# A transformer layer with mixed attention heads and a gated convolutional FFN

A Trainium2 kernel in Tile, and a series of changes to it. Each change is traced through the code, then its result is given.

The kernel projects queries, keys and values, runs attention over two kinds of heads, then does the output projection with a norm and a gated FFN whose up and down products use seven block products each. Most products are built by `mm3` from high and low halves on TensorE, while ScalarE, VectorE and GpSimd split operands, and ScalarE and VectorE evacuate PSUM. `weave` runs the generator `dense_work` (projection and the first output steps) between the units of `attention`; afterwards `Pipeline` loads, prepares and multiplies a list of steps and pops deferred `chores` between them. `Slots` hands out 2 KiB-per-partition SBUF tiles and `Banks` rotates over PSUM pools. Tile orders conflicting accesses by the order of the code, so a DRAM block is only good if the code that writes it comes before the code that reads it.

## The inputs

The reference program's inputs, by name, type and shape:

~~~text
x: float32 [1, 2048, 1024]
w_in: float32 [1, 1024, 3080]
b_forget: float32 [1, 8]
rel_bias: float32 [1, 8, 257]
w_out: float32 [1, 1024, 1024]
ln1_g: float32 [1, 1024]
ln1_b: float32 [1, 1024]
w_up: float32 [1, 1024, 5632]
conv_w: float32 [1, 3, 5632]
conv_b: float32 [1, 5632]
w_down: float32 [1, 2816, 1024]
ln2_g: float32 [1, 1024]
ln2_b: float32 [1, 1024]
~~~

## The kernel

This version passes the check below. Parts that the changes do not touch are left out, as marked.

~~~python
import collections
import itertools
from contextlib import ExitStack
import concourse.bass as bass
import concourse.tile as tile
from concourse import mybir
from concourse._compat import with_exitstack
from concourse.masks import make_identity
F32 = mybir.dt.float32
F32R = mybir.dt.float32r
BF16 = mybir.dt.bfloat16
AF = mybir.ActivationFunctionType
ALU = mybir.AluOpType
AX = mybir.AxisListType
PSUM = bass.MemoryType.PSUM
DRAM = bass.MemoryType.DRAM
P = 128
S = 2048
D = 1024
KT = D // P
HD = 64
NP = 8
CH = 512
HS = S // 2
NCH = S // CH
TQ = CH // P
D_FF = 2816
NF = D_FF // P
BAND = 640
MROW = 96
ALPHA = 2.0 ** 0.25
EPS = 1e-5
SCALE = HD ** -0.5
NEG = -1e30
LOWEST = -3e38
PT = 3
RATE1, RATE2 = 1.2, 0.78
KV, NKB, NSUM = 5, 7, 4
DLY_E = 8
VAT = (1, 1)
WFREE = 8
LAG_P = 3
HP = 1
LAG_S = 4
LAG_R = 14
UNIT = 1.0
UNITB = 1.0
DACC, YB = 3, 1
SLOTS_A, SLOTS_B = 54, 46
HELD = 8
UP_ORDER = (1, 6, 7, 5, 2, 3, 4)
UP_SUMS = {6: ((1, 0),), 7: ((2, 1),), 5: ((1, 1), (3, 2)), 2: ((0, 0),), 3: ((1, 1),), 4: ((2, 2),)}
ADD, SUB = ALU.add, ALU.subtract
DOWN = {
    1: ((0, 0), (1, 1), ADD, (0, 0), (1, 1), ADD, ((1, 1, ADD), (0, 0, ADD))),
    2: ((1, 0), (1, 1), ADD, (0, 0), None, None, ((1, 0, ADD), (1, 1, SUB))),
    3: ((0, 0), None, None, (0, 1), (1, 1), SUB, ((0, 1, ADD), (1, 1, ADD))),
    4: ((1, 1), None, None, (1, 0), (0, 0), SUB, ((0, 0, ADD), (1, 0, ADD))),
    5: ((0, 0), (0, 1), ADD, (1, 1), None, None, ((0, 0, SUB), (0, 1, ADD))),
    6: ((1, 0), (0, 0), SUB, (0, 0), (0, 1), ADD, ((1, 1, ADD),)),
    7: ((0, 1), (1, 1), SUB, (1, 0), (1, 1), ADD, ((0, 0, ADD),)),
}
DOWN_ORDER = (
# ... lines 64 to 68 left out
    ((7,), (), ((1, 0), (1, 1)), ((0, 1), (1, 1))),
)
AHEAD_L, AHEAD_P, RESERVE = 5, 2, 16
DLY_V, DLY_R, DLY_Z = 24, 16, 16
TURN = 2
BIAS = 3
UPFIX = 0
GELUS = 2
YT, YK = 0.6, 0.44
FPOS = 5, 6, 7, 8
OLEAD = 8
XPOS = 8, 5, 3, 1
def f32(ap):
    return ap.bitcast(F32)
@with_exitstack
def hymba_layer(
    ctx: ExitStack,
    tc: tile.TileContext,
    x: bass.AP,
    xT: bass.AP,
    w_qk: bass.AP,
    w_v: bass.AP,
    w_f: bass.AP,
# ... lines 92 to 94 left out
    w_out: bass.AP,
    ln1: bass.AP,
    w_up: bass.AP,
    conv: bass.AP,
# ... lines 99 to 101 left out
):
    nc = tc.nc
    def tl(pool, shape, dt, tag, bufs=None):
        return pool.tile(shape, dt, tag=tag, name=tag, bufs=bufs)
    consts = ctx.enter_context(tc.tile_pool(name="consts", bufs=1))
    dram = ctx.enter_context(tc.tile_pool(name="dram", bufs=1, space=DRAM))
# ... lines 108 to 150 left out
    nc.vector.tensor_copy(sel, sel_f)
    qh_d = tl(dram, [NP, P, S], F32, "qh_d")
    ql_d = tl(dram, [NP, P, S], F32, "ql_d")
    kh_d = tl(dram, [NP, P, S], F32, "kh_d")
    kl_d = tl(dram, [NP, P, S], F32, "kl_d")
    v_d = tl(dram, [2 * NP, P, S // P, P], F32, "v_d")
    cum_d = tl(dram, [8, 2, S], F32, "cum_d")
    sum_d = tl(dram, [NP, NCH, 2, CH], F32, "sum_d")
    rec_d = tl(dram, [NP, NCH, 2, 2, CH], F32, "rec_d")
    y_d = tl(dram, [NP, P, S], F32, "y_d")
    x1_d = tl(dram, [S, D], F32, "x1_d")
    h_d = tl(dram, [NF, P, S], F32, "h_d")
    x1t_d = tl(dram, [NCH, KT, P, CH], F32, "x1t_d")
    halo = tl(consts, [P, 2, NF, 2], F32, "halo")
    cw = tl(consts, [P, 2, NF, 4], F32, "cw")
    nc.sync.dma_start(cw, conv)
    def split(hi, lo, src, hi_eng, lo_eng):
        if hi_eng is nc.scalar:
            nc.scalar.activation(hi, src, AF.Copy)
        else:
            hi_eng.tensor_copy(hi, src)
        lo_eng.tensor_tensor(lo, src, f32(hi), op=ALU.subtract)
    def mm3(acc, wh, wl, mh, ml, first, last):
        nc.tensor.matmul(acc, wh, mh, start=first, stop=False)
        nc.tensor.matmul(acc, wh, ml, start=False, stop=False)
        nc.tensor.matmul(acc, wl, mh, start=False, stop=last)
    class Slots:
        def __init__(self):
            self.now, self.free, self.held = 0, [], {}
        def add(self, pool, n):
            self.free += [(0, (pool, f"slot{i}")) for i in range(n)]
        def get(self, dt=F32):
            self.now += 1
            pool, tag = slot = self.free.pop(0)[1]
            tile = tl(pool, [P, CH], dt, tag)
            self.held[id(tile)] = slot, tile
            return tile
        def put(self, *tiles, delay=0):
            self.free += [(self.now + delay, self.held.pop(id(t))[0]) for t in tiles]
            self.free.sort(key=lambda x: x[0])
    class Banks:
        def __init__(self):
            self.pools, self.n = [], 0
        def add(self, pool, n):
            self.pools += [pool] * n
            self.n = 0
        def get(self):
            self.n += 1
            return tl(self.pools[(self.n - 1) % len(self.pools)], [P, CH], F32, "acc")
    class Choice:
        def __init__(self):
            self.dve = self.pool = 0.0
        def spend(self, dve):
            self.dve += dve
        def fixed(self, eng):
            if eng is nc.vector:
                self.dve += 0.6
            else:
                self.pool += 1.23
            return eng
        def engine(self):
            if self.dve + 0.6 <= self.pool + 1.23 + BIAS:
                self.dve += 0.6
                return nc.vector
            self.pool += 1.23
            return nc.gpsimd
        def tick(self, t):
            self.dve, self.pool = max(0.0, self.dve - t), max(0.0, self.pool - t)
    choice = Choice()
    def load_weights(src, mem):
        raws = [mem.get() for _ in range(2)]
        for n in range(2):
            half = f32(raws[n]).rearrange("p (k m) -> p k m", m=P)
            nc.sync.dma_start(half, src[:, KT // 2 * n : KT // 2 * (n + 1)])
        return raws
    def split_weights(raws, mem):
        ws = []
        for raw in raws:
            ws.append((mem.get(F32R), mem.get(F32R)))
            split(*ws[-1], f32(raw), nc.scalar, nc.gpsimd)
            mem.put(raw)
        return ws
    def weights(src, mem):
        return split_weights(load_weights(src, mem), mem)
    def part(ws, k):
        ks = slice(k % (KT // 2) * P, (k % (KT // 2) + 1) * P)
        return [w[:, ks] for w in ws[k // (KT // 2)]]
    def run_all(work):
        for _ in work:
            pass
    class Stream:
        def __init__(self, work):
            self.work, self.length = work, 0.0
        def step(self):
            t = next(self.work, None)
            self.length += t or 0.0
            return t is not None
    def weave(a, dense, rate):
        done, start = 0.0, dense.length
        for unit in a:
            done += unit
            while dense.length - start < done * rate and dense.step():
                pass
    def projection(mem, banks, state):
        xs = {}
        def load_tokens(c):
            for k in range(KT):
                raw = mem.get()
                nc.sync.dma_start(raw, xT[:, k, c * CH : (c + 1) * CH])
                xs[k, c] = mem.get(F32R), mem.get(F32R)
                split(*xs[k, c], raw, nc.scalar, nc.vector)
                mem.put(raw)
        def gates(c, f):
# ... lines 264 to 277 left out
            nc.vector.tensor_scalar(z, z, 0.0, None, op0=ALU.min)
            before = state.get("cum", 0.0)
            nc.vector.tensor_tensor_scan(u, l, z, before, op0=ALU.add, op1=ALU.subtract)
            end = tl(consts, [8, 1], F32, f"cum_end{c % 2}")
            nc.vector.tensor_copy(end, u[:, CH - 1 : CH])
            state["cum"] = end
            ch, cl = e.bitcast(F32R), l.bitcast(F32R)
            split(ch, cl, u, nc.vector, nc.vector)
            nc.sync.dma_start(cum_d[:, 0, c * CH : (c + 1) * CH], e)
            nc.sync.dma_start(cum_d[:, 1, c * CH : (c + 1) * CH], l)
            mem.put(*tiles, delay=16)
        def value_weights(g):
            ws = []
            for k in range(0, KT, 1 if g == 0 else 2):
                raw, hi, lo = mem.get(), mem.get(F32R), mem.get(F32R)
                if g == 0:
                    n = 264
                    nc.sync.dma_start(raw[:, :256], w_v[g, :, k])
                    nc.sync.dma_start(raw[:, 256:n], w_f[:, k])
                    ws.append((hi[:, :n], lo[:, :n]))
                else:
                    n = CH
                    nc.sync.dma_start(raw.rearrange("p (k d) -> p k d", k=2), w_v[g, :, k : k + 2])
                    ws += [(hi[:, :256], lo[:, :256]), (hi[:, 256:], lo[:, 256:])]
                split(hi[:, :n], lo[:, :n], raw[:, :n], nc.scalar, nc.gpsimd)
                mem.put(raw)
                held.extend((hi, lo))
            return ws
        ahead = weights(w_qk[0, 0], mem)
        for half in range(2):
            chunks = range(half * HS // CH, (half + 1) * HS // CH)
            if half == 0:
                for c in chunks:
                    load_tokens(c)
            for g in range(4):
                for p in (2 * g, 2 * g + 1):
                    for j, (hd, ld) in enumerate(((qh_d, ql_d), (kh_d, kl_d))):
                        ws = ahead or weights(w_qk[p, j], mem)
                        if (p % 2, j) == VAT:
                            held = []
                            vs = value_weights(g)
                        ahead = None
                        if len(mem.free) >= WFREE + (20 if (p % 2, j) < VAT else 0):
                            ahead = weights(w_qk[(2 * p + j + 1) // 2 % NP, (j + 1) % 2], mem)
                        for c in chunks:
                            acc = banks.get()
                            for k in range(KT):
                                mm3(acc, *part(ws, k), *xs[k, c], k == 0, k == KT - 1)
                                yield 0.65
                            hi, lo = mem.get(F32R), mem.get(F32R)
                            sc = SCALE if j == 0 else 1.0
                            nc.scalar.activation(hi, acc, AF.Copy, scale=sc)
                            nc.vector.scalar_tensor_tensor(
                                lo, acc, sc, f32(hi), op0=ALU.mult, op1=ALU.subtract
                            )
                            nc.sync.dma_start(hd[p, :, c * CH : (c + 1) * CH], f32(hi))
                            nc.sync.dma_start(ld[p, :, c * CH : (c + 1) * CH], f32(lo))
                            mem.put(hi, lo, delay=DLY_E)
                        mem.put(*sum(ws, ()))
                nv = 264 if g == 0 else 256
                for c in chunks:
                    if g == 0:
                        f = tl(small, [P, TQ, 8], F32, "f", 2)
                    for t in range(TQ):
                        o = slice(t * P, t * P + P)
                        acc = banks.get()
                        for k in range(KT):
                            mm3(acc[:, :nv], *(x[:, o] for x in xs[k, c]), *vs[k], k == 0, k == KT - 1)
                            yield 0.33
                        if g == 0:
                            nc.vector.tensor_copy(f[:, t], acc[:, 256:264])
                        tile = mem.get(F32R)
                        vt = tile.rearrange("p (h d) -> p h d", d=P)
                        src = acc[:, :256].rearrange("p (h d) -> p h d", d=HD)
                        nc.scalar.activation(vt[:, :, :HD], src, AF.Copy)
                        nc.vector.tensor_tensor(vt[:, :, HD:], src, f32(vt[:, :, :HD]), op=ALU.subtract)
                        nc.sync.dma_start(
                            v_d[4 * g : 4 * g + 4, :, TQ * c + t, :].rearrange("h p d -> p h d"), f32(vt)
                        )
                        mem.put(tile, delay=DLY_E)
                    if g == 0:
                        gates(c, f)
                    if g == 3:
                        mem.put(*(x for k in range(KT) for x in xs[k, c]))
                        if half == 0:
                            load_tokens(c + 2)
                mem.put(*held)
                state["groups"] += 1
        mem.put(*sum(ahead or [], ()))
    def attention_pools(st):
        side = "right"
        def pool(name, bufs, space=bass.MemoryType.SB):
            return st.enter_context(tc.tile_pool(name=name, bufs=bufs, space=space, side=side))
        yp, pp, sm, qp = pool("a_y", 1), pool("a_p", 3), pool("a_sm", 4), pool("a_q", 2)
        kv, cst = pool("a_kv", KV), pool("a_cst", 1)
        ps = pool("a_ps", 2, PSUM), pool("a_pt", 2, PSUM), pool("a_py", YB, PSUM)
        KB = []
        for n in range(NKB):
            t = tl(cst, [P, CH], F32R, f"kb{n}")
            nc.gpsimd.memset(f32(t[HD:P]), 0.0)
            nc.gpsimd.memset(f32(t[MROW : MROW + 1]), 1.0)
            KB.append(t)
        QB = []
        for n in range(2):
            t = tl(cst, [P, CH], F32R, f"qb{n}")
            nc.vector.memset(f32(t[HD:P]), 0.0)
            nc.vector.memset(f32(t[HD : HD + 2]), 1.0)
            QB.append(t)
        return yp, pp, sm, qp, kv, *ps, KB, QB
    def attention(pools, chunks, ready):
        yp, pp, sm, qp, kv, ps_s, ps_t, ps_y, KB, QB = pools
        loads = 0
        steps = 0
        def load_keys(head, p, s, cc):
            nonlocal loads
            h = 2 * p + s
            hs = slice(HD * s, HD * s + HD)
            ks = slice(cc * CH, (cc + 1) * CH)
            kb = KB[loads % len(KB)]
            loads += 1
            ka = tl(kv, [P, CH], F32R, "ka")
# ... lines 399 to 421 left out
        def maxima(p, s, c, head, qs):
# ... lines 423 to 426 left out
            KR = HD + 2
# ... lines 428 to 471 left out
        def logits(p, s, c, head, qs, acc, n, j):
            fox = p < 4
            qa, qb = qs
            KM = MROW + 1
# ... lines 476 to 510 left out
        def join(s, y, yt):
            hs = slice(HD * s, HD * s + HD)
            sw = tl(yp, [P, CH], F32, "sw", 1)
            nc.scalar.activation(sw[hs], y[HD - HD * s : P - HD * s], AF.Copy)
            nc.vector.tensor_tensor(yt[hs], y[hs], sw[hs], op=ALU.add)
# ... lines 516 to 534 left out
        def scale(p, c, yt):
            rr = tl(yp, [4, CH], F32R, "row", 1)
            nc.sync.dma_start(f32(rr), rec_d[p, c].rearrange("s l t -> (s l) t"))
            rb = tl(ps_s, [P, CH], F32, "sc")
            nc.tensor.matmul(rb, sel, rr, start=True, stop=True)
            nc.vector.tensor_tensor(yt, rb, yt, op=ALU.mult)
            nc.sync.dma_start(y_d[p, :, c * CH : (c + 1) * CH], yt)
# ... lines 542 to 561 left out
        def run_later(until):
            while later and later[0][0] <= until:
                later.pop(0)[1]()
        def defer(lag, fn):
            later.append((now + lag, fn))
            later.sort(key=lambda x: x[0])
        def weigh(y, v, ph, pl, w, first, last):
            nc.tensor.matmul(y[:, w], v, ph, start=first, stop=False)
            nc.tensor.matmul(y[:, w], v, pl, start=False, stop=last)
        def close(p, s, c, y, acc):
            if s == 0:
                yts[p, c] = tl(yp, [P, CH], F32, "yt", 3)
                sums[p, c] = acc
            join(s, y, yts[p, c])
            if s == 1:
                defer(LAG_S, lambda: finish(p, c, (sums[p, c], acc)))
                defer(LAG_R, lambda: scale(p, c, yts[p, c]))
        hd, qs, ahead = start(0)
        run_all(ahead)
        for i, (p, s, c) in enumerate(work):
            nhd, nqs, ahead = start(i + 1)
            if p < 4 or c == 0:
                order = list(range(TQ * c + TQ))
            else:
                order = [TQ * c - 1] + list(range(TQ * c - 4, TQ * c - 1)) + list(range(TQ * c, TQ * c + TQ))
            acc = tl(yp, [P, CH], F32, "sums", NSUM)
            y = tl(ps_y, [P, CH], F32, "y")
            pieces = 0
            if i + 1 < len(work):
                c1 = work[i + 1][2]
                pieces = TQ * (c1 + 1 if work[i + 1][0] < 4 else min(2, c1 + 1))
            done = 0
            for n, j in enumerate(order):
                run_later(now)
                tile_of = logits(p, s, c, hd, qs, acc, n, j)
                last = n == len(order) - 1
                defer(LAG_P, lambda y=y, t=tile_of, n=n, last=last: weigh(y, *t, n == 0, last))
                if last:
                    defer(LAG_P, lambda p=p, s=s, c=c, y=y, acc=acc: close(p, s, c, y, acc))
                while done * len(order) < pieces * (n + 1):
                    next(ahead, None)
                    done += 1
                now += 1
                yield UNIT if p < 4 else UNITB
            run_all(ahead)
            hd, qs = nhd, nqs
        while later:
            now += 1
            run_later(now)
    class Step:
        def __init__(self, load, prepare, multiply, slots, time):
            self.load, self.prepare, self.multiply = load, prepare, multiply
            self.slots, self.time = slots, time
    def out_steps(c, mem, zp, banks, state, done):
        cs = slice(c * CH, (c + 1) * CH)
        ys, before = [], []
        def turn(m, z0):
            z, stt = state["z"], state["stt"]
            zt = f32(z0)
            tps = banks.get()
            for t in range(TQ):
                nc.tensor.transpose(tps[:, t * P : t * P + P], zt[:, t * P : t * P + P], ident)
            mem.put(z0)
            j, d = m // 4, m % 4 * P
            for t in range(TQ):
                nc.scalar.activation(f32(z[t][j])[:, d : d + P], tps[:, t * P : t * P + P], AF.Copy)
                if m % 4 == 3:
                    nc.vector.bn_stats(stt[:, t, j], f32(z[t][j]))
        def product_step(m):
            ws = []
            def load():
                if m == 0:
                    for k in range(KT):
                        ys.append(mem.get())
                        nc.sync.dma_start(ys[k], y_d[k, :, cs])
                ws.extend(load_weights(w_out[m], mem))
            def prepare():
                ws[:] = split_weights(ws, mem)
                if m == 0:
                    for k, raw in enumerate(ys):
                        ys[k] = mem.get(F32R), mem.get(F32R)
                        split(*ys[k], raw, nc.scalar, nc.vector)
                        mem.put(raw)
            def multiply():
                if m == 0:
                    state["z"] = [[mem.get() for _ in range(2)] for _ in range(TQ)]
                    state["stt"] = tl(zp, [P, TQ, 2, 6], F32, "bn", 2)
                acc = banks.get()
                for k in range(KT):
                    mm3(acc, *part(ws, k), *ys[k], k == 0, k == KT - 1)
                    yield 0.65
                    if before and k == TURN:
                        turn(*before.pop())
                        yield 0.4
                mem.put(*sum(ws, ()))
                z0 = mem.get()
                zt = f32(z0)
                nc.sync.dma_start(zt, xT[:, m, cs])
                nc.vector.scalar_tensor_tensor(zt, zt, ALPHA, acc, op0=ALU.mult, op1=ALU.add)
                before.append((m, z0))
                if m == KT - 1:
                    mem.put(*sum(ys, ()))
                    turn(*before.pop())
                    yield 0.4
                    done()
            return Step(load, prepare, multiply, 3 if m else 19, 5.4)
        return [product_step(m) for m in range(KT)]
    def scale_add(z, scale, bias, eng):
        if eng is nc.vector:
            nc.vector.scalar_tensor_tensor(z, z, scale, bias, op0=ALU.mult, op1=ALU.add)
        else:
            nc.scalar.activation(z, z, AF.Copy, scale=scale)
            eng.tensor_tensor(z, z, bias, op=ALU.add)
    def out_norm(c, mem, zp, banks, sink, gains, state):
        z = state["z"]
        mv = tl(zp, [P, TQ, 2], F32, "mv", 2)
        sd = tl(zp, [P, TQ], F32, "sd", 2)
        for t in range(TQ):
            nc.vector.bn_aggr(mv[:, t], state["stt"][:, t])
        nc.scalar.activation(sd, mv[:, :, 1], AF.Sqrt, bias=eps_t)
        nc.vector.reciprocal(sd, sd)
        for t in range(TQ):
            for j in range(2):
                zj = f32(z[t][j])
                nc.vector.scalar_tensor_tensor(zj, zj, mv[:, t, 0:1], f32(gains[j]), op0=ALU.subtract, op1=ALU.mult)
                scale_add(zj, sd[:, t : t + 1], f32(gains[2 + j]), nc.gpsimd if j else nc.vector)
                r0 = c * CH + t * P
                nc.sync.dma_start(x1_d[r0 : r0 + P, CH * j : CH * j + CH], zj)
            yield YT
        for k in range(KT):
            tps = banks.get()
            for t in range(TQ):
                zk = f32(z[t][k // 4])[:, k % 4 * P : k % 4 * P + P]
                nc.tensor.transpose(tps[:, t * P : t * P + P], zk, ident)
            z0 = mem.get()
            zt = f32(z0)
            nc.scalar.activation(zt, tps, AF.Copy)
            sink(k, zt)
            mem.put(z0)
            if k % 4 == 3:
                mem.put(*(z[t][k // 4] for t in range(TQ)))
            yield YK
    def convolve(v, src, s, f, before):
        w0, w1, w2, cb = (cw[:, s, f, n : n + 1] for n in range(4))
        nc.scalar.activation(v, src, AF.Identity, bias=cb, scale=w2)
        nc.vector.scalar_tensor_tensor(v[:, 1:], src[:, : CH - 1], w1, v[:, 1:], op0=ALU.mult, op1=ALU.add)
        nc.vector.scalar_tensor_tensor(v[:, 2:], src[:, : CH - 2], w0, v[:, 2:], op0=ALU.mult, op1=ALU.add)
        if before is not None:
            nc.vector.scalar_tensor_tensor(v[:, 0:2], before, w0, v[:, 0:2], op0=ALU.mult, op1=ALU.add)
            nc.vector.scalar_tensor_tensor(v[:, 0:1], before[:, 1:2], w1, v[:, 0:1], op0=ALU.mult, op1=ALU.add)
    def gate(f, c, value, g, mem):
        nc.scalar.activation(f32(g), f32(g), AF.Gelu_apprx_tanh)
        nc.vector.tensor_mul(f32(value), f32(value), f32(g))
        nc.sync.dma_start(h_d[f, :, c * CH : (c + 1) * CH], f32(value))
        mem.put(value, g, delay=DLY_V)
    class Pipeline:
        def __init__(self, mem, steps, chores):
            self.mem, self.steps, self.chores = mem, steps, chores
            self.loaded = self.prepared = 0
        def ahead(self, i, most=None):
            steps = self.steps[:most]
            while self.loaded < min(len(steps), i + AHEAD_L + 1):
                need = steps[self.loaded].slots
                if self.loaded > i + AHEAD_P and len(self.mem.free) < need + RESERVE:
                    break
                steps[self.loaded].load()
                self.loaded += 1
            while self.prepared < min(self.loaded, i + AHEAD_P + 1):
                steps[self.prepared].prepare()
                self.prepared += 1
        def run(self):
            for i, step in enumerate(self.steps):
                self.ahead(i)
                choice.tick(step.time)
                run_all(step.multiply() or ())
                for _ in range(2 if i < 7 else 1):
                    if self.chores:
                        self.chores.popleft()()
            while self.chores:
                self.chores.popleft()()
    def nothing():
        pass
    def ffn_up2(ca, fs, mem, banks, before):
        HK = KT // 2
        xs = {}
        def subtract(o, x, y):
            choice.engine().tensor_tensor(f32(o), f32(x), f32(y), op=ALU.subtract)
        def tokens_step(k):
            b = {}
            def load():
                before(ca + 1, HK + k)
                for n in UP_ORDER:
                    xs[n, k] = mem.get(F32R), mem.get(F32R)
                for i in range(2):
                    for q in range(2):
                        b[i, q] = mem.get()
                        nc.sync.dma_start(f32(b[i, q]), x1t_d[ca + q, HK * i + k])
            def prepare():
                t1, t2, t3, t4 = ts = [mem.get() for _ in range(4)]
                subtract(t1, b[0, 1], b[0, 0])
                subtract(t2, b[1, 1], t1)
                subtract(t3, b[1, 1], b[0, 1])
                subtract(t4, b[1, 0], t2)
                for n, src in zip((1, 6, 7, 5, 2, 3, 4), (b[0, 0], t2, t3, t1, b[1, 0], b[1, 1], t4)):
                    split(*xs[n, k], f32(src), nc.scalar, choice.engine())
                mem.put(*b.values(), *ts)
            return Step(load, prepare, nothing, 22, 0)
        def half(src):
            return src.rearrange("p (k m) -> p k m", m=P)
        def outputs(f, r):
            choice.spend(7.7)
            c = [[f32(r[2 * i + j]) for j in range(2)] for i in range(2)]
            for q in range(2):
                vs = []
                for s in range(2):
                    last = c[s][0][:, CH - 2 :] if q else halo[:, s, f] if ca else None
                    vs.append(mem.get())
                    convolve(f32(vs[s]), c[s][q], s, f, last)
                gate(f, ca + q, *vs, mem)
            if ca + 2 < NCH:
# ... lines 782 to 784 left out
        def block_steps(f):
            a, s, r = {}, {}, {}
            def weight_sum(o, x, y, op):
                if o not in s:
                    s[o] = mem.get()
                choice.engine().tensor_tensor(f32(s[o]), f32(x), f32(y), op=op)
                return s[o]
# ... lines 792 to 800 left out
            def last_used(n):
                used = {7: (a, (0, 0), a, (1, 0), s, 3), 5: (s, 1), 3: (a, (0, 1), s, 2), 4: (a, (1, 1))}.get(n, ())
                return [d[i] for d, i in zip(used[::2], used[1::2])]
            def product_step(n):
                ops = []
                def load():
                    if n == UP_ORDER[0]:
                        for i in range(2):
                            for j in range(2):
                                a[i, j] = mem.get()
                                nc.sync.dma_start(half(f32(a[i, j])), w_up[f, :, i, HK * j : HK * j + HK])
                def prepare():
                    src = operand[n]()
                    ops.extend((mem.get(F32R), mem.get(F32R)))
                    split(*ops, f32(src), nc.scalar, choice.fixed(nc.gpsimd) if UPFIX else choice.engine())
                    mem.put(*last_used(n))
                def multiply():
                    acc = banks.get()
                    for k in range(HK):
                        ks = slice(P * k, P * k + P)
                        mm3(acc, *(o[:, ks] for o in ops), *xs[n, k], k == 0, k == HK - 1)
                    mem.put(*ops)
                    if f == fs[-1]:
                        mem.put(*(o for k in range(HK) for o in xs[n, k]))
                    if n == 1:
                        r[0] = mem.get()
                        nc.scalar.activation(f32(r[0]), acc, AF.Copy)
                    for o, u in UP_SUMS.get(n, ()):
                        choice.spend(0.65)
                        if o not in r:
                            r[o] = mem.get()
                        nc.vector.tensor_tensor(f32(r[o]), acc, f32(r[u]), op=ALU.add)
                    if n == UP_ORDER[-1]:
                        outputs(f, r)
# ... lines 835 to 837 left out
    def ffn_down2(ca, mem, zp, banks, gains, later, end):
        HF = NF // 2
# ... lines 840 to 842 left out
        def residual(i, j):
            for t in range(TQ):
                z = zs[i, j, t] = mem.get()
                r0 = (ca + i) * CH + t * P
                nc.sync.dma_start(f32(z), x1_d[r0 : r0 + P, CH * j : CH * j + CH])
        def combine(u, v, op, eng):
            src, tmp = f32(u), []
            if v is not None:
                tmp = [mem.get()]
                src = f32(tmp[0])
                choice.engine().tensor_tensor(src, f32(u), f32(v), op=op)
            hi, lo = mem.get(F32R), mem.get(F32R)
            split(hi, lo, src, nc.scalar, choice.fixed(eng))
            mem.put(*tmp)
            return hi, lo
        def add(n, t):
            for i, j, op in DOWN[n][6]:
                z = f32(zs[i, j, t])
                scale = 1.0 if (i, j, t) in done else ALPHA
                done.add((i, j, t))
                choice.spend(0.66)
                nc.vector.scalar_tensor_tensor(z, z, scale, accs[n, t], op0=ALU.mult, op1=op)
# ... lines 865 to 889 left out
        def product_step(g, k, n):
            ns, blocks, rows, used = DOWN_ORDER[g]
            (i0, j0), u2, aop, (k0, l0), v2, bop, _ = DOWN[n]
            ops = []
            def load():
                for i, j in ((i0, j0), u2) if u2 else ((i0, j0),):
                    if (i, j, k) not in h:
                        h[i, j, k] = mem.get()
                        cs = slice((ca + i) * CH, (ca + i + 1) * CH)
                        nc.sync.dma_start(f32(h[i, j, k]), h_d[HF * j + k, :, cs])
                if n == ns[0]:
                    for i, j in rows:
                        w[g, k, i, j] = mem.get()
                        r0 = (HF * i + k) * P
                        nc.sync.dma_start(f32(w[g, k, i, j]), w_down[r0 : r0 + P, CH * j : CH * j + CH])
            def prepare():
                ops.extend(combine(h[i0, j0, k], u2 and h[(*u2, k)], aop, nc.vector))
                ops.extend(combine(w[g, k, k0, l0], v2 and w[(g, k, *v2)], bop, nc.gpsimd))
                if n == ns[-1]:
                    mem.put(*(w.pop((g, k, *b)) for b in rows), *(h.pop((*b, k)) for b in used))
            def multiply():
                if k == 0:
                    for t in range(TQ):
                        accs[n, t] = banks.get()
                    if n == ns[0]:
                        for i, j in blocks:
                            residual(i, j)
                        if ns == (5,):
                            later(finish(1, range(TQ)), 2 * TQ + 1)
                hold = end and ns == (7,) and k >= HF - HELD
                if hold:
                    held.append(ops)
                for t in range(TQ):
                    sl = slice(t * P, t * P + P)
                    if not hold:
                        mm3(accs[n, t], *(o[:, sl] for o in ops[:2]), *ops[2:], k == 0, k == HF - 1)
                    elif k == HF - 1:
                        for o in held:
                            mm3(accs[n, t], o[0][:, sl], o[1][:, sl], *o[2:], False, o is ops)
                    if k == HF - 1:
                        add(n, t)
                        if hold:
                            run_all(finish(0, [t]))
                if not hold:
                    mem.put(*ops)
                if k == HF - 1 and ns == (7,) and not end:
                    later(finish(0, range(TQ)), 2 * TQ + 1)
            return Step(load, prepare, multiply, 4, 2.6)
        return [product_step(g, k, n) for g, o in enumerate(DOWN_ORDER) for k in range(HF) for n in o[0]]
    with ExitStack() as st:
        small = st.enter_context(tc.tile_pool(name="small", bufs=1))
        zp = small
        mem, banks = Slots(), Banks()
        mem.add(st.enter_context(tc.tile_pool(name="d_s", bufs=1)), SLOTS_A)
        banks.add(st.enter_context(tc.tile_pool(name="d_ps", bufs=DACC, space=PSUM)), DACC)
        bf_t = tl(small, [8, 1], F32, "bf_t")
        nc.sync.dma_start(bf_t, b_f)
        gains = []
        def to_dram(c):
            def sink(k, zt):
                nc.sync.dma_start(x1t_d[c, k], zt)
                written.add((c, k))
            return sink
        written = set()
        def before(c, k):
            while (c, k) not in written:
                chores.popleft()()
        state = {"groups": 0}
        beats = 0
        chores = collections.deque()
        def later(work, n):
            chores.extend([lambda: next(work, None)] * n)
        def load_norms():
            for n in range(4):
                nc.sync.dma_start(f32(gains[n]), ln2[n // 2, n % 2 * CH : n % 2 * CH + CH].partition_broadcast(P))
        def normed(c, state):
            def done():
                later(out_norm(c, mem, zp, banks, to_dram(c), gains, state), KT + TQ + 1)
                if c == NCH - 1:
                    chores.append(load_norms)
            return done
        def dense_work():
            yield from projection(mem, banks, state)
            for n in range(4):
                gains.append(mem.get())
                src = ln1[n // 2, n % 2 * CH : n % 2 * CH + CH]
                nc.sync.dma_start(gains[n], src.partition_broadcast(P))
            for c in range(2):
                part = {}
                for step in out_steps(c, mem, zp, banks, part, normed(c, part)):
                    step.load()
                    step.prepare()
                    for t in step.multiply():
                        yield t
                        if chores and not beat(3):
                            chores.popleft()()
        def beat(n):
            nonlocal beats
            beats += 1
            return beats % n
        dense = Stream(dense_work())
        def projected(groups):
            while state["groups"] < groups:
                dense.step()
        with ExitStack() as inner:
            projected(1)
            pools = attention_pools(inner)
            weave(attention(pools, [0, 1], lambda p: projected(p // 2 + 1)), dense, RATE1)
            weave(attention(pools, [2, 3], lambda p: projected(4 + p // 2 + 1)), dense, RATE2)
        side = dict(side="right")
        mem.add(st.enter_context(tc.tile_pool(name="r_s", bufs=1, **side)), SLOTS_B)
        banks.add(st.enter_context(tc.tile_pool(name="r_ps", bufs=8 - DACC, space=PSUM, **side)), 8 - DACC)
        first, up01 = ffn_up2(0, range(NF), mem, banks, before)
        second, up23 = ffn_up2(2, range(NF), mem, banks, before)
        outs = []
        for c in range(2, NCH):
            state = {}
            outs.append(out_steps(c, mem, zp, banks, state, normed(c, state)))
        outs = outs[0] + outs[1]
        lead = outs[:OLEAD]
        for n, i in enumerate(FPOS):
            lead.insert(n + i, first[n])
        down01 = ffn_down2(0, mem, zp, banks, gains, later, False)
        for n, i in zip(range(4), XPOS):
            down01.insert(len(down01) - i, second[n])
        down23 = ffn_down2(2, mem, zp, banks, gains, later, True)
        work = Pipeline(mem, lead + up01 + outs[OLEAD:] + down01 + up23 + down23, chores)
        work.ahead(0, 1)
        while dense.step():
            pass
        work.run()
def _pack(inputs):
    import numpy as np
    g = {k: np.asarray(v) for k, v in inputs.items()}
    x = g["x"][0]
    w_in = g["w_in"][0]
    nA = 3 * 512 + 8
    cols = {
        0: (0, 512, 1024),
        1: (nA, nA + 512, nA + 1024),
    }
    def kt(w):
        return w.reshape(KT, P, w.shape[1]).transpose(1, 0, 2)
    w_qk = np.stack([
        np.stack([kt(w_in[:, cols[p // 4][j] + P * (p % 4) :][:, :P]) for j in range(2)])
        for p in range(NP)
    ])
    w_v = np.stack([kt(w_in[:, cols[i][2] + 256 * j :][:, :256]) for i in range(2) for j in range(2)])
    w_f = kt(w_in[:, 1536:1544])
    d = (BAND - P) + np.arange(P)[:, None] - np.arange(BAND)[None, :]
    band = g["rel_bias"][0][:, np.clip(d, -128, 128) + 128]
    d = np.arange(2 * P)[None, :] - np.arange(P)[:, None]
    band_t = g["rel_bias"][0][:, np.clip(d, -128, 128) + 128]
    w_up = g["w_up"][0].reshape(KT, P, 2, NF, P).transpose(3, 1, 2, 0, 4)
    conv = np.concatenate([g["conv_w"][0], g["conv_b"]], axis=0)
    conv = conv.reshape(4, 2, NF, P).transpose(3, 1, 2, 0)
    arrays = {
        "x": x,
        "xT": kt(x.T),
        "w_qk": w_qk,
        "w_v": w_v,
        "w_f": w_f,
        "b_f": g["b_forget"][0][:, None],
        "band": band,
        "band_t": band_t,
        "w_out": g["w_out"][0].reshape(KT, P, KT, P).transpose(2, 1, 0, 3),
        "ln1": np.concatenate([g["ln1_g"], g["ln1_b"]], axis=0),
        "w_up": w_up,
        "conv": conv,
        "w_down": g["w_down"][0],
        "ln2": np.concatenate([g["ln2_g"], g["ln2_b"]], axis=0),
    }
    return {k: np.ascontiguousarray(v) for k, v in arrays.items()}
def kernel(**inputs):
# ... lines 1064 to 1067 left out
    for name, a in _pack(inputs).items():
        arrays[f"in_{name}_dram"] = a
        args.append(
            nc.dram_tensor(f"in_{name}_dram", a.shape, mybir.dt.from_np(a.dtype), kind="ExternalInput").ap()
        )
    args.append(nc.dram_tensor("out_dram", (S, D), F32, kind="ExternalOutput").ap())
# ... lines 1074 to 1078 left out
~~~

## The check

Each version is built for the chip and then run in the instruction-level simulator with its race detector on. The run must end, and the outputs must be finite and agree with the reference within bounds. A version can fail by a data race (a PSUM bank conflict among them), a semaphore race, a deadlock, NaN or inf, wrong values, a read of memory that it has not written, or a refusal by the build. The simulator fills memory that was never written with NaN and refuses most reads of bytes that still belong to an earlier tile. Tile gives a tile its slot at its first write; tiles of one tag take their slots in the order in which the code first writes them, while other ready work may be reordered; a deadlock over slots is found when the kernel is built.

## Change 1, to the kernel above

~~~diff
--- before.py
+++ after.py
@@ -45,7 +45,7 @@
 LAG_R = 14
 UNIT = 1.0
 UNITB = 1.0
-DACC, YB = 3, 1
+DACC, YB, SB, TB = 2, 2, 2, 2
 SLOTS_A, SLOTS_B = 54, 46
 HELD = 8
 UP_ORDER = (1, 6, 7, 5, 2, 3, 4)
~~~

The change cuts `DACC` from 3 to 2, raises `YB` from 1 to 2, and defines `SB` and `TB`, which nothing shown reads yet. Two things are to be checked: whether two `d_ps` banks suffice for an open `acc` and each `tps` taken before it closes, and whether the `Banks` rotation over two `d_ps` and six `r_ps` banks never asks for a bank held until later work.

Inside `dense_work` a `product_step` takes one `acc`, and `turn` and the `out_norm` chores take a `tps` only between its yields. Each `tps` has its transposes and ScalarE copies emitted before the code reaches another `banks.get`, so one `acc` and one `tps` are live at a time: two banks. `projection` holds one `acc`. With the attention pools the sum is 2 + 2 + 2 + 2 = 8, the banks per partition that the Trainium skill's PSUM page gives.

When `r_ps` is added, `n` restarts at 0. The weaves leave `dense` at the end of `m = 3` of `c = 1`, so its tail makes 10 calls: four `acc`, five `tps` in `turn`, one in `out_norm`. Then come 8 calls for `c = 1`, 24 for `c = 2`, 22 × 7 = 154 in `up01` and 16 for `c = 3`, 212 in all.

212 modulo 8 is 4, so the first four `accs` of `down01` sit at positions 4 to 7, all in `r_ps`. Two `r_ps` and both `d_ps` banks stay free for the last `out_norm`, whose `tps` come singly. Every bank wait is on earlier code.

Verdict: it passes the check.

Result: the version passed the check.

## Change 2, to the kernel above

~~~diff
--- before.py
+++ after.py
@@ -34,7 +34,7 @@
 NEG = -1e30
 LOWEST = -3e38
 PT = 3
-RATE1, RATE2 = 1.2, 0.78
+RATE1, RATE2 = 1.2, 0.7
 KV, NKB, NSUM = 5, 7, 4
 DLY_E = 8
 VAT = (1, 1)
~~~

The change lowers `RATE2` from 0.78 to 0.7, so less of `dense` is woven into the second attention pass and more is left after it. Two things are to be checked: whether the shifted count of `banks.get` calls after `r_ps` is added keeps each `tps` off pools whose banks all hold open `accs`, and whether `mem.free` covers the longer tail beside `work.ahead(0, 1)`.

The second weave has 352 units, which now pull 246.4 of `dense` and stop at the end of `m = 6` of `c = 0`. After `r_ps` is added the tail makes 27 calls: 3 for `m = 7`, 16 for `c = 1`, 8 in the `out_norm` of `c = 0`. Another 202 follow before `down01`: 8 and 24 for chunks 1 and 2, 154 in `up01`, 16 for chunk 3. 229 modulo 8 is 5, so the first `accs` take positions 5, 6, 7 and 0: three `r_ps` banks of five and one `d_ps` bank of three. Two banks stay free in each pool for the last `out_norm`, which uses one `tps` at a time. Earlier steps hold one `acc` and one `tps`.

`work.ahead(0, 1)` cuts the list to one step, which holds 16 `ys` and 4 `ws`. Beside these 20 the tail holds 4 `gains`, 16 `ys`, two sets of 8 `z`, up to 5 weight slots in a split and one `z0`: 62 of 100. When `dense` ends, `gains`, that step and the `z` of `c = 1` hold 32, a number that `RATE2` does not enter.

Verdict: it passes the check.

Result: the version passed the check.

## Change 3, on top of change 1

~~~diff
--- before.py
+++ after.py
@@ -34,7 +34,7 @@
 NEG = -1e30
 LOWEST = -3e38
 PT = 3
-RATE1, RATE2 = 1.2, 0.78
+RATE1, RATE2 = 1.2, 0.7
 KV, NKB, NSUM = 5, 7, 4
 DLY_E = 8
 VAT = (1, 1)
@@ -77,6 +77,7 @@
 YT, YK = 0.6, 0.44
 FPOS = 5, 6, 7, 8
 OLEAD = 8
+RIGHT_T, FIRST = 60, 60
 XPOS = 8, 5, 3, 1
 def f32(ap):
     return ap.bitcast(F32)
@@ -176,12 +177,12 @@
         nc.tensor.matmul(acc, wl, mh, start=False, stop=last)
     class Slots:
         def __init__(self):
-            self.now, self.free, self.held = 0, [], {}
-        def add(self, pool, n):
-            self.free += [(0, (pool, f"slot{i}")) for i in range(n)]
+            self.now, self.next, self.free, self.held = 0, 0, [], {}
+        def add(self, pool, n, delay=0):
+            self.free += [(self.now + delay, (pool, f"slot{i}")) for i in range(n)]
         def get(self, dt=F32):
             self.now += 1
-            pool, tag = slot = self.free.pop(0)[1]
+            pool, tag = slot = self.free.pop(self.next)[1]
             tile = tl(pool, [P, CH], dt, tag)
             self.held[id(tile)] = slot, tile
             return tile
@@ -370,7 +371,7 @@
             return st.enter_context(tc.tile_pool(name=name, bufs=bufs, space=space, side=side))
         yp, pp, sm, qp = pool("a_y", 1), pool("a_p", 3), pool("a_sm", 4), pool("a_q", 2)
         kv, cst = pool("a_kv", KV), pool("a_cst", 1)
-        ps = pool("a_ps", 2, PSUM), pool("a_pt", 2, PSUM), pool("a_py", YB, PSUM)
+        ps = pool("a_ps", SB, PSUM), pool("a_pt", TB, PSUM), pool("a_py", YB, PSUM)
         KB = []
         for n in range(NKB):
             t = tl(cst, [P, CH], F32R, f"kb{n}")
@@ -718,8 +719,8 @@
         def __init__(self, mem, steps, chores):
             self.mem, self.steps, self.chores = mem, steps, chores
             self.loaded = self.prepared = 0
-        def ahead(self, i, most=None):
-            steps = self.steps[:most]
+        def ahead(self, i):
+            steps = self.steps
             while self.loaded < min(len(steps), i + AHEAD_L + 1):
                 need = steps[self.loaded].slots
                 if self.loaded > i + AHEAD_P and len(self.mem.free) < need + RESERVE:
@@ -996,9 +997,6 @@
             pools = attention_pools(inner)
             weave(attention(pools, [0, 1], lambda p: projected(p // 2 + 1)), dense, RATE1)
             weave(attention(pools, [2, 3], lambda p: projected(4 + p // 2 + 1)), dense, RATE2)
-        side = dict(side="right")
-        mem.add(st.enter_context(tc.tile_pool(name="r_s", bufs=1, **side)), SLOTS_B)
-        banks.add(st.enter_context(tc.tile_pool(name="r_ps", bufs=8 - DACC, space=PSUM, **side)), 8 - DACC)
         first, up01 = ffn_up2(0, range(NF), mem, banks, before)
         second, up23 = ffn_up2(2, range(NF), mem, banks, before)
         outs = []
@@ -1014,9 +1012,18 @@
             down01.insert(len(down01) - i, second[n])
         down23 = ffn_down2(2, mem, zp, banks, gains, later, True)
         work = Pipeline(mem, lead + up01 + outs[OLEAD:] + down01 + up23 + down23, chores)
-        work.ahead(0, 1)
+        side = dict(side="right")
+        mem.add(st.enter_context(tc.tile_pool(name="r_s", bufs=1, **side)), SLOTS_B, RIGHT_T)
+        n = 0
         while dense.step():
-            pass
+            n += 1
+            if n == FIRST:
+                mem.next = -1
+                work.ahead(-AHEAD_L)
+                work.steps[0].prepare()
+                work.prepared = 1
+                mem.next = 0
+        banks.add(st.enter_context(tc.tile_pool(name="r_ps", bufs=8 - DACC, space=PSUM, **side)), 8 - DACC)
         work.run()
 def _pack(inputs):
     import numpy as np
~~~

The change lowers `RATE2`, uses `SB` and `TB`, stamps the `r_s` slots with a delay, and loads and prepares the first pipeline step from the list's end inside the `dense` tail, adding `r_ps` afterwards. Two things are to be checked: whether `work.ahead(-AHEAD_L)` has loaded `steps[0]` before its `prepare` runs, and whether the two `d_ps` banks alone carry every `acc` and `tps` of that tail.

The weaves leave 82 yields of `dense`: 10 of `m = 7` in `c = 0` and 72 of `c = 1`. Count 60 falls in `m = 5` of `c = 1`. There `gains` hold 4 slots, `ys` 16, `ws` 4 and `z` 8; the 13 chores of `c = 0` have run, so its `z` is back. Of 100 slots 68 are free. `ahead(-AHEAD_L)` has limit 1 and compares 68 with 19 + 16 = 35, so it loads `steps[0]`; its prepare limit is -2, so it prepares nothing. The explicit `prepare()` then finds `ys` and `ws` filled, and `prepared = 1` matches `loaded = 1`. The `y_d` blocks of chunk 2 were written in the second weave. `mem.next = -1` only picks another free slot, whose old readers are earlier code.

In the tail each `tps` is filled and copied out between two yields, beside at most one open `acc`, and the early step takes no bank, so two `d_ps` banks carry it. Adding `r_ps` restarts `n`; 202 calls later the first `accs` take positions 2 to 5, four of the six `r_ps` banks, which leaves two there and both in `d_ps` for the last `out_norm`.

Verdict: it passes the check.

Result: the version passed the check.

## Change 4, to the kernel above

~~~diff
--- before.py
+++ after.py
@@ -718,8 +718,8 @@
         def __init__(self, mem, steps, chores):
             self.mem, self.steps, self.chores = mem, steps, chores
             self.loaded = self.prepared = 0
-        def ahead(self, i, most=None):
-            steps = self.steps[:most]
+        def ahead(self, i):
+            steps = self.steps
             while self.loaded < min(len(steps), i + AHEAD_L + 1):
                 need = steps[self.loaded].slots
                 if self.loaded > i + AHEAD_P and len(self.mem.free) < need + RESERVE:
@@ -741,15 +741,15 @@
                 self.chores.popleft()()
     def nothing():
         pass
-    def ffn_up2(ca, fs, mem, banks, before):
+    def ffn_up2(ca, fs, mem, banks):
         HK = KT // 2
         xs = {}
+        before, steps = [], []
         def subtract(o, x, y):
             choice.engine().tensor_tensor(f32(o), f32(x), f32(y), op=ALU.subtract)
         def tokens_step(k):
             b = {}
             def load():
-                before(ca + 1, HK + k)
                 for n in UP_ORDER:
                     xs[n, k] = mem.get(F32R), mem.get(F32R)
                 for i in range(2):
@@ -946,14 +946,7 @@
         nc.sync.dma_start(bf_t, b_f)
         gains = []
         def to_dram(c):
-            def sink(k, zt):
-                nc.sync.dma_start(x1t_d[c, k], zt)
-                written.add((c, k))
-            return sink
-        written = set()
-        def before(c, k):
-            while (c, k) not in written:
-                chores.popleft()()
+            return lambda k, zt: nc.sync.dma_start(x1t_d[c, k], zt)
         state = {"groups": 0}
         beats = 0
         chores = collections.deque()
@@ -996,11 +989,13 @@
             pools = attention_pools(inner)
             weave(attention(pools, [0, 1], lambda p: projected(p // 2 + 1)), dense, RATE1)
             weave(attention(pools, [2, 3], lambda p: projected(4 + p // 2 + 1)), dense, RATE2)
+        while dense.step():
+            pass
         side = dict(side="right")
         mem.add(st.enter_context(tc.tile_pool(name="r_s", bufs=1, **side)), SLOTS_B)
         banks.add(st.enter_context(tc.tile_pool(name="r_ps", bufs=8 - DACC, space=PSUM, **side)), 8 - DACC)
-        first, up01 = ffn_up2(0, range(NF), mem, banks, before)
-        second, up23 = ffn_up2(2, range(NF), mem, banks, before)
+        first, up01 = ffn_up2(0, range(NF), mem, banks)
+        second, up23 = ffn_up2(2, range(NF), mem, banks)
         outs = []
         for c in range(2, NCH):
             state = {}
@@ -1014,9 +1009,6 @@
             down01.insert(len(down01) - i, second[n])
         down23 = ffn_down2(2, mem, zp, banks, gains, later, True)
         work = Pipeline(mem, lead + up01 + outs[OLEAD:] + down01 + up23 + down23, chores)
-        work.ahead(0, 1)
-        while dense.step():
-            pass
         work.run()
 def _pack(inputs):
     import numpy as np
~~~

The change removes `before`, `written` and the early `work.ahead(0, 1)`, and drains `dense` before the right-hand pools open, while `out_norm` still runs through `chores`. Two things are to be checked: whether the `chores` that write `x1t_d` have run before each `tokens_step` load that reads it, and whether `d_s` and the three `d_ps` banks alone suffice for the rest of `dense_work`.

`done` for `c = 1` runs after the last yield of `dense_work`, so its 13 `out_norm` chores are all still queued when `dense` is drained. The 13 of `c = 0` are gone: `c = 1` yields 72 times and every third yield pops one. `run` calls `ahead(0)` before it pops anything. `gains` and the `z` of `c = 1` hold 12 of 100 slots; loading the first five `outs` steps takes 10 + 4 × 2 = 18, so 70 are free. The sixth entry, at `FPOS` 5, is `first[0]`, and 70 is above 22 + `RESERVE`, so it loads at once.

That load reads `x1t_d[ca + q, HK * i + k]`, which includes `x1t_d[1, 0]`. Its only writer is the sink in the fifth chore, after four norm chores, and two chores are popped per step, so it comes after step 2. Tile sees a read followed by a write and makes the write wait. The whole 128 × 512 block is read before anything has been stored there.

The drain itself is covered: at most 42 of 54 `d_s` slots and two of three `d_ps` banks are in use. The unwritten block then enters `t1` to `t4` and the token operands made from them.

Verdict: it produces NaN or inf.

Result: the version produced NaN or inf.

~~~text
NonfiniteError: x1t_d_112 has 65536 nan elements, 100%
~~~
